# A change to a kernel

A Trainium2 kernel in Tile. Each change is traced through the code before it is run; then its result is given, and at the end why.

## The inputs

From the reference program:

~~~python
D_MODEL = 1024
BATCH = 1
SEQ = 4096
DEPTH = 1
D_MIX = D_MODEL
HEAD_DIM = 64
N_HEADS = 8
N_KV_HEADS = 2
Q_PER_KV = N_HEADS // N_KV_HEADS
D_ATTN = N_HEADS * HEAD_DIM
D_KV = N_KV_HEADS * HEAD_DIM
WINDOW = 128
BLOCK = 128
N_GM_GROUPS = 8
GM_GROUP_DIM = 64
D_GM = N_GM_GROUPS * GM_GROUP_DIM
CHUNK = 128
D_IN = D_ATTN + 2 * D_KV + D_ATTN + 3 * D_GM
EPS = 1e-6
NEG_INF = -1e30
kernel_name = "hymba_style_bidir_attn_gmlp_hybrid"
_first_inputs = setup_inputs
_narrow_inputs = setup_inputs
_drawn_inputs = setup_inputs
def setup_inputs(seed: int = 0) -> dict:
    key = jax.random.key(seed)
    ks = jax.random.split(key, 12)
    f32 = jnp.float32
    x = jax.random.normal(ks[0], (BATCH, SEQ, D_MODEL), f32)
    c = jax.random.normal(ks[1], (BATCH, D_MODEL), f32)
    w_ada = jax.random.normal(ks[2], (DEPTH, D_MODEL, 3 * D_MODEL), f32) * D_MODEL ** -0.5
    b_ada = jax.random.normal(ks[3], (DEPTH, 3 * D_MODEL), f32) * 0.02
    norm_gain = 1.0 + 0.01 * jax.random.normal(ks[4], (DEPTH, D_MODEL), f32)
    w_in = jax.random.normal(ks[5], (DEPTH, D_MODEL, D_IN), f32) * D_MODEL ** -0.5
    q_gain = 1.0 + 0.01 * jax.random.normal(ks[6], (DEPTH, HEAD_DIM), f32)
    k_gain = 1.0 + 0.01 * jax.random.normal(ks[7], (DEPTH, HEAD_DIM), f32)
    sink = jax.random.normal(ks[8], (DEPTH, N_HEADS), f32) * 0.5
    w_s = jax.random.normal(ks[9], (DEPTH, N_GM_GROUPS, CHUNK, CHUNK), f32) * (0.5 * CHUNK ** -0.5)
    b_s = 1.0 + 0.01 * jax.random.normal(ks[10], (DEPTH, N_GM_GROUPS, CHUNK), f32)
    w_out = jax.random.normal(ks[11], (DEPTH, D_MIX, D_MODEL), f32) * D_MIX ** -0.5
    return {"x": x, "c": c, "w_ada": w_ada, "b_ada": b_ada, "norm_gain": norm_gain,
            "w_in": w_in, "q_gain": q_gain, "k_gain": k_gain, "sink": sink,
            "w_s": w_s, "b_s": b_s, "w_out": w_out}
def setup_inputs(seed=0):
    import zlib
    import numpy as np
    out = dict(_first_inputs(seed))
    spreads = {}
    factors = {'norm_gain': 8.0, 'q_gain': 8.0, 'k_gain': 8.0, 'sink': 8.0, 'b_s': 8.0}
    for name, (base, spread) in spreads.items():
        noise = np.random.default_rng([zlib.crc32(name.encode()), seed]).standard_normal(out[name].shape)
        drawn = base * np.exp(spread * noise) if base else spread * noise
        out[name] = __import__('jax').numpy.asarray(drawn.astype(out[name].dtype))
    for name, factor in factors.items():
        out[name] = (out[name] * factor).astype(out[name].dtype)
    return out
def setup_inputs(seed=0):
    out = dict(_narrow_inputs(seed))
    wider = {'norm_gain': 3.51, 'q_gain': 6.61, 'k_gain': 7.17, 'b_s': 6.65}
    for name, times in wider.items():
        mean = out[name].mean()
        out[name] = (mean + times * (out[name] - mean)).astype(out[name].dtype)
    return out
def setup_inputs(seed=0):
    import zlib
    import numpy as np
    out = dict(_drawn_inputs(seed))
    spreads = {}
    factors = {}
    for name, (base, spread) in spreads.items():
        noise = np.random.default_rng([zlib.crc32(name.encode()), seed]).standard_normal(out[name].shape)
        drawn = base * np.exp(spread * noise) if base else spread * noise
        out[name] = __import__('jax').numpy.asarray(drawn.astype(out[name].dtype))
    for name, factor in factors.items():
        out[name] = (out[name] * factor).astype(out[name].dtype)
    return out
~~~

## The kernel

This version passes the check below. Parts that the changes do not touch are left out, as marked.

~~~python
import math
from contextlib import ExitStack
import concourse.bass as bass
import concourse.tile as tile
from concourse import mybir
from concourse.masks import make_identity
F32 = mybir.dt.float32
F32R = mybir.dt.float32r
AF = mybir.ActivationFunctionType
ALU = mybir.AluOpType
AX = mybir.AxisListType
PSUM = bass.MemoryType.PSUM
DRAM = bass.MemoryType.DRAM
P = 128
S = 4096
D = 1024
KC = D // P
NB = S // P
NH = 8
NKV = 2
QPK = NH // NKV
HD = 64
NG = 8
DA = NH * HD
DKV = NKV * HD
DG = NG * HD
C1 = 2 * DA + 2 * DKV
C2 = 3 * DG
EPS = 1e-6
MASKED = -1e34
TUNE = dict(pin0=4, pin1=4, pinx=1, pinb=1, sqb=2, gfb=3, pk=3, pq=0, pg=0, bg0=4, vm=[[], ["v0", "v1", "v2", "v3",
            "v4"], ["v5", "v6", "v7"]], wv0=0.145, wvd=0.15, vx=0.2,
            silu=0.45, ksplit=2, sb=["q1", "g0", "g1", "q0", "q2", "g2"], ch0=28, load=0.02, split=0.0,
            stats=0.525, bg=0.1, qk0=0.08, qkd=0.035, pt0=0.485, ptd=0.0715, pvlag=0.31, trg=0.5,
            fin=0.99, trk=0.93, trq=0.9, order="kqg", unch=0, hp2=30, hpx=0, qeng="V")
def body(tc, x, xT, c, cT, w_adaT, b_adaT, w_gate, b_gate, ngT, w_in, q_gain, k_gain, sink, wsT, bsT, w_out, out):
    nc = tc.nc
    V, A, G, T = nc.vector, nc.scalar, nc.gpsimd, nc.tensor
# ... lines 39 to 45 stand in the diff
    chained = [False]
    def pe(ins):
        if chained[0]:
            tc.keep_in_program_order(ins)
    def mm(ps, lhsT, rhs, start, stop):
        pe(T.matmul(ps, lhsT, rhs, start=start, stop=stop))
    def tr(ps, src):
        pe(T.transpose(ps, src, ident))
    def flat(t):
        return t.rearrange("p a b -> p (a b)")
    ident = const.tile([P, P], F32, name="ident")
    ones = const.tile([P, P], F32, name="ones")
    mhalf = const.tile([P, 16], F32, name="mhalf")
    rstd = const.tile([P, NB], F32, name="rstd")
    gcol = const.tile([P, KC], F32, name="gcol")
# ... lines 61 to 66 left out
    def rsqrt_mean(dst, src, n, width):
        V.tensor_scalar(dst, src, 1.0 / n, EPS, ALU.mult, ALU.add)
        G.tensor_tensor(dst, dst, mhalf[:, :width], ALU.pow)
    def proj_ops(ps, n, xh, xl, wh, wl, c0, first=True, last=True):
        def one(k, j):
            l, r = ((xh, wh), (xh, wl), (xl, wh))[j]
            mm(ps[:, :n], l[k] if isinstance(l, list) else l[:, k], r[k][:, c0 : c0 + n], first and k == 0 and j == 0, last and k == KC - 1 and j == 2)
        return [[(lambda k=k, j=j: one(k, j)) for j in range(3)] for k in range(KC)]
    def split_x(pool, xr, b, eng, bufs=2, pin=False):
        xh = pool.tile([P, KC, P], F32R, tag="xh", name=f"xh{b}", bufs=bufs)
        xl = pool.tile([P, KC, P], F32R, tag="xl", name=f"xl{b}", bufs=bufs)
        A.copy(xh, xr)
        ins = eng.tensor_tensor(xl, xr, xh.bitcast(F32), ALU.subtract)
        if pin:
            tc.keep_in_program_order(ins)
        return xh, xl
    def load_xT(pool, b, bufs=2, tail=False):
# ... lines 84 to 86 left out
    ps_mm, ps_s, ps_t, ps_o = (
        ctx.enter_context(tc.tile_pool(name=f"ps_{t}", bufs=2, space=PSUM)) for t in ("mm", "s", "t", "o")
# ... lines 89 to 96 left out
    base = ctx.enter_context(tc.tile_pool(name="base", bufs=1))
    right = ExitStack()
    wr = right.enter_context(tc.tile_pool(name="w1", bufs=1, side="right"))
    CA = DA + 2 * DKV
    w1h, w1l, wgh, wgl = [], [], [], []
    for k in range(KC):
        w1h.append(wr.tile([P, CA], F32R, name=f"w1h{k}"))
        w1l.append(wr.tile([P, CA], F32R, name=f"w1l{k}"))
    for k in range(KC):
        wgh.append(base.tile([P, DA], F32R, tag=f"h{k}", name=f"wgh{k}"))
        wgl.append(base.tile([P, DA], F32R, tag=f"l{k}", name=f"wgl{k}"))
    bias1 = base.tile([P, C1], F32, tag="bias1", name="bias1")
    ap = base
# ... lines 110 to 112 left out
    kgain = cp.tile([P, HD], F32, name="kgain")
# ... lines 114 to 116 left out
    for j in range(NKV):
        G.memset(kT[j][1][HD:].bitcast(F32), 0.0)
# ... lines 119 to 125 left out
    def load_tok(b, pool=None):
        d = blk[b]
        xt = (pool or ap).tile([P, D], F32, tag="xtok", name=f"xtok{b}", bufs=1)
        ins = nc.sync.dma_start(xt, x[b * P : (b + 1) * P])
        if b >= NS and TUNE["pinx"]:
            tc.keep_in_program_order(ins)
        d["xt"] = xt
    def stats1(b):
        xt = blk[b]["xt"]
        A.activation(xt, xt, AF.Square, accum_out=rstd[:, b : b + 1])
        rsqrt_mean(rstd[:, b : b + 1], rstd[:, b : b + 1], D, 1)
    def split1(b):
        blk[b]["xh"], blk[b]["xl"] = split_x(ap, blk[b]["xr"], b, G, pin=TUNE["pin0"] <= b <= TUNE["pin1"])
    def post(b, n, ps):
        {"k": post_kv, "q": post_q, "g": post_g}[n](b, ps)
    def main1(b, n, ps, done):
# ... lines 142 to 146 left out
        fs = [f for kk in proj_ops(ps, w, blk[b]["xh"], blk[b]["xl"], wh, wl, c0) for f in kk]
# ... lines 148 to 151 left out
    def mains1(i):
        parts = []
        if NS <= i < NB:
            parts = [(i, n) for n in TUNE["order"]]
        if i == NB - 1:
            parts.remove((i, "g"))
        if i == NB:
            parts = [(NB - 1, "g")]
        if i >= NB:
            parts += [(f, "f") for f in TUNE["vm"][i - NB]]
# ... lines 162 to 169 left out
    NC = 4
    NF = 8
    xs, w2, vfs = {}, {}, {}
    raws2, n_split = {}, {"x": 0, "v": 0}
    fill = [f for part in TUNE["vm"] for f in part]
    last_use = {int(f[1]): n for n, f in enumerate(fill)}
    def load_v(b):
        if b < NF:
            raws2[b] = load_xT(base, b, tail=True)
    def split_v(b):
        while n_split["x"] < NF and (n_split["x"] < 2 or last_use[n_split["x"] - 2] < b):
            n = n_split["x"]
            xs[n] = split_x(base, raws2[n], f"{n}v", G)
            n_split["x"] += 1
            load_v(n + 2)
    def split_wf(upto):
        while n_split["v"] < min(upto, KC // 2):
            n_split["v"] += 1
            split_w2(n_split["v"] - 1)
    def evac_v(b, ps):
# ... lines 190 to 202 stand in the diff
        box = {}
        def start():
            split_v(fill.index(f))
            split_wf(KC)
            box["f"] = [q for kk in proj_ops(ps, DG, *xs[b], *w2["v"], 0) for q in kk]
        def end():
            evac_v(b, ps)
            split_v(fill.index(f) + 1)
        ops = [(0, start)] + [(216, lambda n=n: box["f"][n]()) for n in range(3 * KC)]
        return ops + [(0, end)]
    with tc.tile_pool(name="start", bufs=1) as st:
        scb = st.tile([P, D], F32, name="scb")
        qgain = st.tile([P, HD], F32, name="qgain")
        make_identity(nc, ident)
        V.memset(ones, 1.0)
        V.memset(mhalf, -0.5)
        for h in range(NH):
            G.memset(pow2[:, h : h + 1], float(2 ** (h + 1)))
        G.memset(pow2[:, NH:], 1.0)
        nc.sync.dma_start(scb, c.to_broadcast([P, D]))
        A.activation(scb, scb, AF.Silu)
        nc.sync.dma_start(scolg, cT)
        A.activation(scolg, scolg, AF.Silu)
# ... lines 226 to 228 left out
        def ada_col(part, k, dst):
            w = st.tile([P, D], F32, tag="wada", name=f"wada{part}_{k}", bufs=4)
            r0 = part * D + k * P
# ... lines 232 to 242 left out
        def start_x(b):
            blk[b] = {}
            if b < 2:
                blk[b]["xh"], blk[b]["xl"] = split_x(base, xr0 if b == 0 else load_xT(base, b), b, V if b == 0 else G)
            else:
                xh, xl = [], []
                for i in range(2):
                    t = [base.tile([P, KC // 2, P], (F32, F32R, F32R)[j], tag=("ph", "ph", "pl")[j], name=f"x2{i}{j}", bufs=4)
                         for j in range(3)]
                    nc.sync.dma_start(t[0], xT[b][:, i * KC // 2 : (i + 1) * KC // 2])
                    A.copy(t[1], t[0])
                    G.tensor_tensor(t[2], t[0], t[1].bitcast(F32), ALU.subtract)
                    xh += [t[1][:, k] for k in range(KC // 2)]
                    xl += [t[2][:, k] for k in range(KC // 2)]
                blk[b]["xh"], blk[b]["xl"] = xh, xl
            blk[b]["ops"] = [
                proj_ops(pss[b, n], w, blk[b]["xh"], blk[b]["xl"], wh, wl, c0, n != "k" or b != 1, n != "k" or b != 0)
# ... lines 260 to 262 left out
        def masks():
            tmp = st.tile([P, D], F32, tag="xtok", name="tmp", bufs=1)
            jmp, tmpd = tmp[:, :P], tmp[:, P : 4 * P].rearrange("p (r i) -> p r i", r=3)
            G.iota(jmp, pattern=[[1, P]], base=0, channel_multiplier=-1, allow_small_or_imprecise_dtypes=True)
            tc.keep_in_program_order(V.tensor_scalar_add(tmpd[:, 0], jmp, -128.0))
            G.affine_select(out=tmpd[:, 0], in_=tmpd[:, 0], compare_op=ALU.is_ge, fill=MASKED, base=0,
                            pattern=[[1, P]], channel_multiplier=-1)
            tc.keep_in_program_order(V.tensor_scalar_mul(tmpd[:, 1], jmp, -1.0))
            tc.keep_in_program_order(V.tensor_tensor(tmpd[:, 1], tmpd[:, 1], jmp, ALU.min))
            tc.keep_in_program_order(V.tensor_scalar(tmpd[:, 2], jmp, -1.0, -128.0, ALU.mult, ALU.add))
            G.affine_select(out=tmpd[:, 2], in_=tmpd[:, 2], compare_op=ALU.is_ge, fill=MASKED, base=0,
# ... lines 274 to 278 left out
        def bias_step(k):
            ada_col(0, k, shift)
            sk, (raw, rawg) = shift[:, k : k + 1], raws[k]
            V.tensor_add(sk, sk, bada[:, 0, k : k + 1])
            if k == 0:
                V.tensor_scalar_mul(bias1[:, :CA], raw, sk)
                A.activation(bias1[:, CA:], rawg, AF.Copy, scale=sk)
            else:
                V.scalar_tensor_tensor(bias1[:, :CA], raw, sk, bias1[:, :CA], ALU.mult, ALU.add)
                t = base.tile([P, 2, DA], F32, tag="qT", name=f"tb{k}", bufs=2)[:, 0]
                A.activation(t, rawg, AF.Copy, scale=sk)
                G.tensor_tensor(bias1[:, CA:], bias1[:, CA:], t, ALU.add)
        xr0 = None
        def scale_step(k):
# ... lines 293 to 296 left out
            raw = st.tile([P, CA], F32, tag="raw", name=f"w1raw{k}", bufs=4)
            tag, bufs = ("th", 1) if k % 4 == 3 else ("gf", 3)
            rawg = base.tile([P, DA], F32, tag=tag, name=f"wgraw{k}", bufs=bufs)
            raws.append((raw, rawg))
            nc.sync.dma_start(raw, w_in[k * P : (k + 1) * P, :CA])
            if k == 0:
                xr0 = load_xT(base, 0)
            nc.sync.dma_start(rawg, w_in[k * P : (k + 1) * P, CA:C1])
            A.activation(w1h[k], raw, AF.Copy, scale=gk)
            if k == 0:
                start_x(0)
            A.activation(wgh[k], rawg, AF.Copy, scale=gk)
        scale_step(0)
        for k in range(KC):
            (raw, rawg), gk = raws[k], gcol[:, k : k + 1]
            if k + 1 < KC:
                scale_step(k + 1)
            V.scalar_tensor_tensor(w1l[k], raw, gk, w1h[k].bitcast(F32), ALU.mult, ALU.subtract)
            t = base.tile([P, DA], F32, tag="qf", name=f"tg{k}", bufs=2)
            G.tensor_scalar(t, rawg, gk, 1.0, ALU.mult, ALU.mult)
            G.tensor_tensor(wgl[k], t, wgh[k].bitcast(F32), ALU.subtract)
# ... lines 318 to 330 left out
            for b in range(NS - (k == 0 or k == KC - 1)):
                for kk in (0, 1) if b == NS - 1 and k == 1 else (k,):
                    for g in blk[b]["ops"]:
                        for f in g[kk]:
                            f()
        nc.sync.dma_start(qgain, q_gain.to_broadcast([P, HD]))
        nc.sync.dma_start(kgain, k_gain.to_broadcast([P, HD]))
        nc.sync.dma_start(sinkb, sink.to_broadcast([P, NH]))
        for i, g in enumerate(blk[NS - 1]["ops"]):
            for f in g[KC - 1]:
                f()
            if i == 0:
                T.matmul(pk2[:, W2:], ones, bias1[:, DA : DA + W2], start=True, stop=True)
                A.copy(bias1[:, DA : DA + W2], pk2[:, W2:])
        V.scalar_tensor_tensor(kgain, kgain, 1.0 / math.sqrt(HD), qgain, ALU.mult, ALU.mult)
        V.tensor_scalar_mul(nsink, sinkb, -1.0)
    hq = p1.enter_context(tc.tile_pool(name="q1", bufs=1, reuse_waits="tile"))
    hp = p1.enter_context(tc.tile_pool(name="h1", bufs=2, reuse_waits="tile"))
    def alloc_qk(b):
        d = blk[b]
        if "ss" not in d:
            d["ss"] = hp.tile([P, NH + NKV], F32, tag="ss", name=f"ss{b}")
            d["sq"] = hq.tile([P, NH + NKV, HD], F32, tag="sq", name=f"sq{b}", bufs=TUNE["sqb"])
    def post_kv(b, pk):
# ... lines 355 to 357 left out
        kvf = hq.tile([P, 2, NKV, HD], F32, tag="kvf", name=f"kvf{b}", bufs=2)
# ... lines 359 to 361 left out
        A.activation(d["sq"][:, NH:], kvf[:, 0], AF.Square)
        d["done"] = d.get("done", 0) + 1
        v = kvf[:, 1]
        vs = hp.tile([P, NKV, 2, HD], F32R, tag="vs", name=f"vs{b}", bufs=5)
        A.mul(vs[:, :, 0], v, 0.5)
        V.scalar_tensor_tensor(vs[:, :, 1], v, 0.5, vs[:, :, 0].bitcast(F32), ALU.mult, ALU.subtract)
# ... lines 368 to 373 left out
    def post_q(b, pq):
        d = blk[b]
        rs = rstd[:, b : b + 1]
        qf = base.tile([P, NH, HD], F32, tag="qf", name=f"qf{b}", bufs=2)
        V.scalar_tensor_tensor(flat(qf), pq, rs, bias1[:, :DA], ALU.mult, ALU.add)
# ... lines 379 to 384 left out
    def rnorm(b, c0, c1):
        sq, ss = blk[b]["sq"][:, c0:c1], blk[b]["ss"][:, c0:c1]
        V.tensor_reduce(ss, sq, axis=AX.X, op=ALU.add)
# ... lines 388 to 398 left out
    def norm_k(b):
        d = blk[b]
        ss, k = d["ss"], d["k"]
        E = G if b < TUNE["pk"] else V
        E.tensor_mul(k, k, ss[:, NH:].unsqueeze(2).to_broadcast([P, NKV, HD]))
        E.tensor_mul(k, k, kgain.unsqueeze(1).to_broadcast([P, NKV, HD]))
    def norm_q(b):
        d = blk[b]
        ss, qf = d["ss"], d["q"]
# ... lines 408 to 413 left out
    def tr_k(b):
        pt = ps_t.tile([P, P], F32, tag="t", name=f"pkT{b}")
        tr(pt, flat(blk[b]["k"]))
        for j in range(NKV):
            src = pt[j * HD : (j + 1) * HD]
# ... lines 419 to 422 left out
    def tr_q(b):
# ... lines 424 to 429 left out
        for e in range(2):
            src = pt[e * HD : (e + 1) * HD]
# ... lines 432 to 466 left out
        A.activation(t, t, AF.Exp, bias=m[:, i : i + 1], scale=-1.0, accum_out=d["den", j][:, i : i + 1])
# ... lines 468 to 519 left out
    def bg_bias2(n):
        k, t = divmod(n, 3)
# ... lines 522 to 525 left out
        ins = nc.sync.dma_start(w, w_in[k * P : (k + 1) * P, C1 + c0 : C1 + c0 + 512])
        if TUNE["pinb"]:
            tc.keep_in_program_order(ins)
# ... lines 529 to 533 left out
    def end_bias2(t):
# ... lines 535 to 537 left out
        A.copy(acc, pb)
    def sides1(i):
        s = []
        def add(pos, f):
            s.append((pos, len(s), f))
        if 5 <= i + 2 < NB:
            add(TUNE["load"], lambda: load1(i + 2))
        if NS < i + 1 < NB:
# ... lines 546 to 554 left out
        if 0 <= a < NB:
            for b in range(NB):
# ... lines 557 to 562 left out
            for n, (j, q) in enumerate(seq):
# ... lines 564 to 567 left out
        if i == NB - 1:
# ... lines 569 to 572 left out
        if i == NB:
# ... lines 574 to 576 left out
        if i <= NB:
# ... lines 578 to 580 left out
    def run_iter(i):
# ... lines 582 to 585 left out
        for cst, f in ops:
            while side and side[0][0] * total <= t:
                side.pop(0)[2]()
# ... lines 589 to 592 left out
    def end_bias1(c0, w):
        pb = ps_mm.tile([P, 512], F32, tag="mm", name=f"pb1_{c0}")
        mm(pb[:, :w], ones, bias1[:, c0 : c0 + w], True, True)
        A.copy(bias1[:, c0 : c0 + w], pb[:, :w])
# ... lines 597 to 602 left out
    for kk in proj_ops(pss[2, "g"], DA, blk[2]["xh"], blk[2]["xl"], wgh, wgl, 0):
        for f in kk:
# ... lines 605 to 614 left out
    vr = None
    pending = list(range(KC // 2))
    loaded = {}
    def load_w2():
        if not pending:
            return
        k2 = pending.pop(0)
        name = f"w2raw{k2}"
        c0 = C1 + DG
        if k2 == 1:
            raw = []
            for j in range(2):
                raw.append(base.tile([P, DG], F32, tag="bgw", name=f"{name}_{j}", bufs=2))
                nc.sync.dma_start(raw[j], w_in[(2 * k2 + j) * P : (2 * k2 + j + 1) * P, c0 : c0 + DG])
        else:
            if k2 == 0:
                t = base.tile([P, D], F32, tag="xtok", name=name, bufs=1).rearrange("p (k c) -> p k c", k=2)
            else:
                t = vr.tile([P, 2, DG], F32, tag="raw2", name=name, bufs=3)
            raw = [t[:, j] for j in range(2)]
            src = w_in[2 * k2 * P : (2 * k2 + 2) * P, c0 : c0 + DG]
            nc.sync.dma_start(t, src.rearrange("(k p) c -> p k c", p=P))
        loaded[k2] = raw
    def split_w2(k2):
        raw = loaded.pop(k2)
        for j in range(2):
# ... lines 641 to 643 left out
            r = raw[j]
            if j == 0:
                V.tensor_scalar_mul(h, r, gk)
                V.scalar_tensor_tensor(l, r, gk, h.bitcast(F32), ALU.mult, ALU.subtract)
            else:
                G.tensor_scalar(r, r, gk, 1.0, ALU.mult, ALU.mult)
                A.copy(h, r)
                G.tensor_tensor(l, r, h.bitcast(F32), ALU.subtract)
        load_w2()
    for i in range(NS, NB + LAG):
        chained[0] = TUNE["ch0"] < i < NB + TUNE["unch"]
        run_iter(i)
        if i == NB - 1:
            right.close()
            vr = right.enter_context(tc.tile_pool(name="w2v", bufs=1, side="right", reuse_waits="tile"))
            w2["v"] = [[vr.tile([P, DG], F32R, tag=f"{t}{k}", name=f"w2v{t}{k}") for k in range(KC)] for t in "hl"]
# ... lines 660 to 664 left out
    pp = p2.enter_context(tc.tile_pool(name="pp", bufs=1, reuse_waits="tile"))
    H = KC // 2
    NP = NB // 2
    ORDER = (("A11", "B11", "X"), ("S2", "T2", "Y"), ("S3", "T3", "Z"), ("S1", "T1", "Y"), ("A12", "B21", "X"),
             ("S4", "B22", "Y"), ("A22", "T4", "Z"))
    SETS = tuple(m for _, m, _ in ORDER)
    wts, staged, raw3, opnd, sums3, banks, E, chunk = {}, {}, {}, {}, {}, {}, {}, {}
    gate = []
    def operand(pool, n, tag, bufs):
        o = pool.tile([P, 2, H, P], F32R, tag=tag, name=f"o{n}", bufs=bufs)
        opnd[n] = o[:, 0], o[:, 1]
    for n in ("A11", "S2"):
        operand(pp, n, f"o{n}", 1)
    for n in ("S1", "S2"):
        sums3[n] = pp.tile([P, 512], F32, name=f"sum{n}")
    ts = []
    for i, t in enumerate(("qf", "qf", "gf", "th", "qT", "qT", "gf", "ph", "pl", "ph", "pl", "ph", "pl", "ph")):
        n = {"qf": 2, "gf": 3, "th": 1, "qT": 2, "ph": 4, "pl": 4}[t]
        if t == "qT":
            q = base.tile([P, 2, 512], F32R, tag=t, name=f"wst{i}", bufs=n)
            ts += [q[:, 0], q[:, 1]]
        else:
            ts.append(base.tile([P, 512], F32R, tag=t, name=f"wst{i}", bufs=n))
    wts["T3"], wts["T1"] = (ts[:4], ts[4:8]), (ts[8:12], ts[12:])
    for e, t, n in (("uA", "bgw", 2), ("gs0", "bgw", 2), ("yb0", "gf", 3), ("yb1", "pl", 4)):
        E[e] = base.tile([P, 512], F32, tag=t, name=f"e_{e}", bufs=n)
    t4raw = [E["uA"], E["gs0"], E["yb0"], E["yb1"]]
    def split2(b):
# ... lines 693 to 702 stand in the diff
        for kk in proj_ops(ps, DG, *xs[b], *w2["v"], 0):
# ... lines 704 to 717 stand in the diff
            for gi in range(2):
                g = 2 * g2 + gi
                for i, (l, r) in enumerate(((wsh, vh), (wsh, vl), (wsl, vh))):
                    mm(ps[:, gi], l[:, g], flat(r[:, g]), i == 0, i == 2)
            sv = pb.tile([P, NC, 2, HD], F32, tag="sv", name=f"svt{b0}_{g2}", bufs=3)
# ... lines 723 to 743 stand in the diff
            mm(ps, ones, gate[0][:, cs], True, True)
            V.tensor_tensor(gate[0][:, cs], ps, w[:, cs], ALU.add)
    def hl_w(m, k, src, eng):
        h, l = wts[m][0][k], wts[m][1][k]
        A.copy(h, src)
# ... lines 749 to 755 stand in the diff
            for i, m in enumerate(("B11", "T2")):
                wts[m] = [[base.tile([P, 512], F32R, tag=f"{t}{H * i + j}", name=f"w{m}{t}{j}") for j in range(H)] for t in "hl"]
        chunk["ug"] = []
        for kk in (k, k + H):
            t = load_ug(kk)
            A.activation(t, t, AF.Copy, scale=gcol[:, kk : kk + 1])
            chunk["ug"].append(t)
    def sums_w(ra, rb, t):
        V.tensor_tensor(t[:, 0], ra[:, 1], ra[:, 0], ALU.subtract)
        V.tensor_tensor(t[:, 1], rb[:, 1], t[:, 0], ALU.subtract)
        V.tensor_tensor(ra[:, 1], rb[:, 1], ra[:, 1], ALU.subtract)
    def ug_sums(k):
        ra, rb = chunk["ug"]
        t = vr.tile([P, 2, DG], F32, tag="raw2", name=f"ugsum{k}", bufs=3)
        sums_w(ra, rb, t)
        V.tensor_tensor(t4raw[k], rb[:, 0], t[:, 1], ALU.subtract)
        hl_w("B11", k, ra[:, 0], G)
        chunk["t"] = t
    def ug_split(k):
        ra, t = chunk["ug"][0], chunk["t"]
        hl_w("T1", k, t[:, 0], G)
        hl_w("T2", k, t[:, 1], V)
        hl_w("T3", k, ra[:, 1], G)
    def ug_direct(k, t):
        gk = gcol[:, k + H : k + H + 1]
        h, l = (wts["B21"][a][k] for a in range(2))
        A.activation(h, t[:, 0], AF.Copy, scale=gk)
# ... lines 783 to 806 stand in the diff
        staged[m, i] = t
    def split_wm(m, i):
        t = staged.pop((m, i))
        for j in range(2):
            hl_w(m, 2 * i + j, t[:, j], (V, G)[j])
    def load3(p):
        for i in range(2):
            if p < NP:
                nc.sync.dma_start(raw3[p % 2][i], xT[2 * p + i])
            else:
                for h in range(2):
                    nc.sync.dma_start(raw3[p % 2][i][:, H * h : H * h + H], yT[2 * (p - NP) + i][h])
        if p < NP:
            nc.sync.dma_start(gate[0][:, D:], rT[:, 2 * p * P : 2 * (p + 1) * P].to_broadcast([P, 2 * P]))
    def norm3(p):
        if p < NP:
            for i, eng in enumerate((V, G)):
                r = raw3[p % 2][i]
                eng.tensor_tensor(r, r, gate[0][:, D + i * P : D + (i + 1) * P].unsqueeze(1).to_broadcast([P, KC, P]), ALU.mult)
    def quarters(p):
        r = raw3[p % 2]
        return {f"A{i + 1}{h + 1}": flat(r[i][:, H * h : H * h + H]) for i in range(2) for h in range(2)}
    def sum3(p, names):
        q = quarters(p) | sums3
        for n in names:
            a, b, op = {"S1": ("A21", "A22", ALU.add), "S2": ("S1", "A11", ALU.subtract),
                        "S3": ("A11", "A21", ALU.subtract), "S4": ("A12", "S2", ALU.subtract)}[n]
            G.tensor_tensor(sums3[n], q[a], q[b], op)
    def prep3(p, i):
        n = ORDER[i][0]
        src = (quarters(p) | sums3)[n]
        h, l = opnd[n]
        A.copy(flat(h), src)
        V.tensor_tensor(flat(l), src, flat(h).bitcast(F32), ALU.subtract)
    def prod3(p, i):
        n, m, z = ORDER[i]
        if i < 3:
            pool, t = {"X": (ps_mm, "mm"), "Y": (ps_o, "o"), "Z": (ps_s, "s")}[z]
            banks[z] = pool.tile([P, 512], F32, tag=t, name=f"o{z}{p}")
        ps, (xh, xl), (wh, wl) = banks[z], opnd[n], wts[m]
        for k in range(H):
            for j, (l, r) in enumerate(((xh, wh), (xh, wl), (xl, wh))):
                pe(T.matmul(ps, l[:, k], r[k], start=i < 3 and k == 0 and j == 0, stop=k == H - 1 and j == 2,
# ... lines 850 to 856 stand in the diff
        def times_sv(gs, sv):
            A.activation(gs, gs, AF.Silu)
            G.tensor_tensor(gs, gs, sv, ALU.mult)
        if i == 0:
            V.tensor_tensor(p1, X, bias2[:, 2 * DG :], ALU.add)
# ... lines 862 to 869 stand in the diff
            times_sv(gs1, E["sv1"])
        if i == 4:
            V.tensor_tensor(uA, X, bias2[:, :DG], ALU.add)
        if i == 5:
            V.tensor_tensor(gs0, Y, p1, ALU.add)
            times_sv(gs0, E["sv0"])
            V.tensor_tensor(uA, uA, gs0, ALU.mult)
        if i == 6:
            V.tensor_tensor(uB, Z, uB, ALU.add)
            V.tensor_tensor(uB, uB, gs1, ALU.mult)
    def tr_y(p):
        for c, n in enumerate(("uA", "uB")):
            pt = ps_t.tile([P, 4, P], F32, tag="t", name=f"yT{p}_{c}")
            for i in range(4):
                tr(pt[:, i], E[n][:, i * P : (i + 1) * P])
            y = E[f"yb{c}"]
            A.copy(y, flat(pt))
            nc.scalar.dma_start(yT[2 * p + c][1], y.rearrange("p (a b) -> p a b", a=4))
    XQ = (("gs0", "sv0", "gs1", "sv1"), ("uA", "uB", "yb0", "yb1"))
    def load_x3(p):
        for n in range(4):
            i, h = divmod(n, 2)
            r0 = (2 * (p - NP) + i) * P
            nc.sync.dma_start(E[XQ[p % 2][n]], x[r0 : r0 + P, h * 512 : (h + 1) * 512])
    def post_out(p, i):
        p1, u2, u4 = E["p1"], gate[0][:, :512], gate[0][:, 512:D]
        x11, x12, x21, x22 = (E[n] for n in XQ[p % 2])
        z = None
        if i == 0:
            A.copy(p1, banks["X"])
            G.tensor_tensor(x12, x12, p1, ALU.add)
        if i == 1:
            V.tensor_tensor(u2, banks["Y"], p1, ALU.add)
            G.tensor_tensor(x21, x21, u2, ALU.add)
        if i == 3:
            V.tensor_tensor(u4, banks["Y"], p1, ALU.add)
            G.tensor_tensor(x22, x22, u4, ALU.add)
            z, dst, b, h = "Z", x22, 1, 1
        if i == 4:
            z, dst, b, h = "X", x11, 0, 0
        if i == 5:
            z, dst, b, h = "Y", x12, 0, 1
        if i == 6:
            z, dst, b, h = "Z", x21, 1, 0
        if z:
            V.tensor_tensor(dst, banks[z], dst, ALU.add)
            r0 = (2 * (p - NP) + b) * P
            nc.sync.dma_start(out[r0 : r0 + P, h * 512 : (h + 1) * 512], dst)
    pbs = ExitStack()
    pb = pbs.enter_context(tc.tile_pool(name="pb", bufs=1, reuse_waits="tile"))
    wsh = pb.tile([P, NG, P], F32R, name="wsh")
    wsl = pb.tile([P, NG, P], F32R, name="wsl")
    bs = pb.tile([P, NG], F32, name="bs")
# ... lines 923 to 942 stand in the diff
            pt = ps_t.tile([P, P], F32, tag="t", name="prT")
# ... lines 944 to 961 stand in the diff
        if b == 15:
            end_gate()
# ... lines 964 to 977 stand in the diff
    for n, t, bufs in (("S3", "xh", 2), ("S1", "xl", 2), ("A12", "xh", 2), ("S4", "xl", 2), ("A22", "xtok", 1)):
        operand(base, n, t, bufs)
# ... lines 980 to 1008 stand in the diff
                for n in ("S3", "S4"):
                    sums3[n] = pc.tile([P, 512], F32, name=f"sum{n}")
# ... lines 1011 to 1044 stand in the diff
def kernel(x, c, w_ada, b_ada, norm_gain, w_in, q_gain, k_gain, sink, w_s, b_s, w_out):
    import numpy as np
    import concourse.bacc as bacc
    from concourse.bass_utils import run_bass_kernel_spmd
    def cols(a, n):
        return np.ascontiguousarray(np.asarray(a).reshape(n, KC, P).transpose(2, 0, 1))
    x = np.asarray(x).reshape(S, D)
    w_ada = np.asarray(w_ada).reshape(D, 3 * D)
    b_ada = np.asarray(b_ada).reshape(3, D)
    arrays = {
        "x": np.ascontiguousarray(x),
        "xT": np.ascontiguousarray(x.reshape(NB, P, KC, P).transpose(0, 3, 2, 1)),
        "c": np.ascontiguousarray(np.asarray(c).reshape(1, D)),
        "cT": cols(c, 1).reshape(P, KC),
        "w_adaT": np.ascontiguousarray(w_ada[:, : 2 * D].T),
        "b_adaT": cols(b_ada[:2], 2),
        "w_gate": np.ascontiguousarray(w_ada[:, 2 * D :]),
        "b_gate": np.ascontiguousarray(b_ada[2:3]),
        "ngT": cols(norm_gain, 1).reshape(P, KC),
        "w_in": np.ascontiguousarray(np.asarray(w_in).reshape(D, C1 + C2)),
        "q_gain": np.ascontiguousarray(np.asarray(q_gain).reshape(1, HD)),
        "k_gain": np.ascontiguousarray(np.asarray(k_gain).reshape(1, HD)),
        "sink": np.ascontiguousarray(np.asarray(sink).reshape(1, NH)),
        "wsT": np.ascontiguousarray(np.asarray(w_s).reshape(NG, P, P).transpose(2, 0, 1)),
        "bsT": np.ascontiguousarray(np.asarray(b_s).reshape(NG, P).T),
        "w_out": np.ascontiguousarray(np.asarray(w_out).reshape(D, D)),
    }
    nc = bacc.Bacc("TRN2", target_bir_lowering=False, num_devices=1)
    args = [
        nc.dram_tensor(n, a.shape, mybir.dt.from_np(a.dtype), kind="ExternalInput").ap() for n, a in arrays.items()
    ]
    args.append(nc.dram_tensor("out", (S, D), F32, kind="ExternalOutput").ap())
# ... lines 1077 to 1079 left out
    return r.results[0]["out"].reshape(1, S, D)
~~~

## The check

Each version is built for the chip and then run in the instruction-level simulator with its race detector on. The run must end, and the outputs must be finite and agree with the reference within bounds. A version can fail by a data race, a semaphore race, a deadlock, NaN or inf, wrong values, a read of memory that it has not written, or a refusal by the build. The simulator fills memory that was never written with NaN and refuses most reads of bytes that still belong to an earlier tile. Tile gives a tile its slot at its first write; tiles of one tag take their slots in the order in which the code first writes them, while other ready work may be reordered; a deadlock over slots is found when the kernel is built.

## Change 1, to the kernel above

~~~diff
--- before.py
+++ after.py
@@ -39,7 +39,7 @@
     ctx = ExitStack()
     const = ctx.enter_context(tc.tile_pool(name="const", bufs=1))
     dram = ctx.enter_context(tc.tile_pool(name="dram", bufs=1, space=DRAM))
-    svB = [dram.tile([P, DG], F32, name=f"sv{b}") for b in range(NB)]
+    svB = [dram.tile([4, P, DG], F32, name=f"sv{b}") for b in range(NB // 4)]
     rT = dram.tile([1, S], F32, name="rT")
     yT = [[dram.tile([P, 4, P], F32, name=f"yT{b}_{h}") for h in range(2)] for b in range(NB)]
     wB = {m: dram.tile([P, KC // 2, 512], F32, name=f"wB_{m}") for m in ("B11", "T2", "T3", "T1", "B21", "B22", "T4")}
@@ -190,13 +190,6 @@
         pool, tag, bufs = (base, f"h{b}", 1) if NC <= b < NF else (vr, "vf", NC)
         vfs[b] = pool.tile([P, NG, HD], F32, tag=tag, name=f"vf{b}", bufs=bufs)
         V.scalar_tensor_tensor(flat(vfs[b]), ps, rstd[:, b : b + 1], bias2[:, DG : 2 * DG], ALU.mult, ALU.add)
-    def norm_v(b, sq):
-        vf = vfs[b]
-        A.activation(sq, vf, AF.Square)
-        ss = base.tile([P, NG], F32, tag="ssv", name=f"ssv{b}", bufs=4)
-        V.tensor_reduce(ss, sq, axis=AX.X, op=ALU.add)
-        rsqrt_mean(ss, ss, HD, NG)
-        V.tensor_mul(vf, vf, ss.unsqueeze(2).to_broadcast([P, NG, HD]))
     def main_f(f):
         b = int(f[1])
         ps = ps_mm.tile([P, 512], F32, tag="mm", name=f"pv2_{b}")
@@ -693,10 +686,8 @@
         raw = load_xT(base, b)
         xh = base.tile([P, KC, P], F32R, tag="xh", name=f"xh{b}", bufs=2)
         xl = base.tile([P, KC, P], F32R, tag="xl", name=f"xl{b}", bufs=2)
-        for i, eng in enumerate((G, V)):
-            k = slice(i * H, (i + 1) * H)
-            A.copy(xh[:, k], raw[:, k])
-            eng.tensor_tensor(xl[:, k], raw[:, k], xh[:, k].bitcast(F32), ALU.subtract)
+        A.copy(xh, raw)
+        G.tensor_tensor(xl, raw, xh.bitcast(F32), ALU.subtract)
         xs[b] = xh, xl
     def proj2(b):
         ps = bank("mo", f"pv2_{b}")
@@ -704,14 +695,25 @@
             for f in kk:
                 f()
         evac_v(b, ps)
-    def norm2(b):
-        sq = base.tile([P, D], F32, tag="xtok", name=f"sqv{b}", bufs=1)
-        norm_v(b, sq[:, :DG].rearrange("p (g d) -> p g d", g=NG))
+    def norm_a(b):
+        sq = base.tile([P, 2, NG, HD], F32, tag="xtok", name=f"sqv{b}", bufs=1)
+        ss = base.tile([P, 2 * NG], F32, tag="ssv", name=f"ssv{b}", bufs=2)
+        for i in range(2):
+            A.activation(sq[:, i], vfs[b + i], AF.Square)
+            V.tensor_reduce(ss[:, i * NG : (i + 1) * NG], sq[:, i], axis=AX.X, op=ALU.add)
+        rsqrt_mean(ss, ss, HD, 2 * NG)
+        sss[b] = ss
+    def norm_b(b):
+        ss = sss.pop(b)
+        for i in range(2):
+            vf = vfs[b + i]
+            V.tensor_mul(vf, vf, ss[:, i * NG : (i + 1) * NG].unsqueeze(2).to_broadcast([P, NG, HD]))
     def hl_v(b):
-        c = b % NC
-        vf = vfs.pop(b)
-        A.copy(vh[:, :, c], vf)
-        V.tensor_tensor(vl[:, :, c], vf, vh[:, :, c].bitcast(F32), ALU.subtract)
+        for n in (b, b + 1):
+            c = n % NC
+            vf = vfs.pop(n)
+            A.copy(vh[:, :, c], vf)
+            V.tensor_tensor(vl[:, :, c], vf, vh[:, :, c].bitcast(F32), ALU.subtract)
     def mix(b0):
         for g2 in range(NG // 2):
             ps = ps_s.tile([P, 2, NC * HD], F32, tag="s", name=f"sv{b0}_{g2}")
@@ -723,21 +725,21 @@
             for gi in range(2):
                 g = 2 * g2 + gi
                 A.activation(sv[:, :, gi], ps[:, gi].rearrange("p (c e) -> p c e", c=NC), AF.Identity, bias=bs[:, g : g + 1])
-            for c in range(NC):
-                nc.scalar.dma_start(svB[b0 + c][:, g2 * P : (g2 + 1) * P], sv[:, c].rearrange("p a e -> p (a e)"))
+            nc.scalar.dma_start(svB[b0 // NC][:, :, g2 * P : (g2 + 1) * P].rearrange("c t e -> t c e"),
+                                sv.rearrange("p c a e -> p c (a e)"))
     def bg_gate(k):
         if k == 0:
             gate.append(base.tile([P, C1], F32, tag="bias1", name="gate"))
         g = gate[0][:, :D]
         w = vr.tile([P, D], F32, tag="raw2", name=f"wg{k}", bufs=3)
-        nc.sync.dma_start(w, w_gate[k * P : (k + 1) * P])
+        tc.keep_in_program_order(nc.sync.dma_start(w, w_gate[k * P : (k + 1) * P]))
         if k == 0:
             V.tensor_scalar_mul(g, w, scolg[:, 0:1])
         else:
             V.scalar_tensor_tensor(g, w, scolg[:, k : k + 1], g, ALU.mult, ALU.add)
     def end_gate():
         w = vr.tile([P, D], F32, tag="raw2", name="bgate", bufs=3)
-        nc.sync.dma_start(w, b_gate.to_broadcast([P, D]))
+        tc.keep_in_program_order(nc.sync.dma_start(w, b_gate.to_broadcast([P, D])))
         for i in range(2):
             cs = slice(i * 512, (i + 1) * 512)
             ps = ps_t.tile([P, 512], F32, tag="t", name=f"gps{i}")
@@ -749,7 +751,8 @@
         eng.tensor_tensor(l, src, h.bitcast(F32), ALU.subtract)
     def load_ug(k):
         t = vr.tile([P, 2, DG], F32, tag="raw2", name=f"ugraw{k}", bufs=3)
-        nc.sync.dma_start(t, w_in[k * P : (k + 1) * P, C1:].rearrange("p (t c) -> p t c", t=3)[:, 0::2])
+        tc.keep_in_program_order(
+            nc.sync.dma_start(t, w_in[k * P : (k + 1) * P, C1:].rearrange("p (t c) -> p t c", t=3)[:, 0::2]))
         return t
     def ug_rows(k):
         if k == 0:
@@ -783,24 +786,31 @@
         V.scalar_tensor_tensor(l, t[:, 0], gk, h.bitcast(F32), ALU.mult, ALU.subtract)
         G.tensor_scalar(t[:, 1], t[:, 1], gk, 1.0, ALU.mult, ALU.mult)
         hl_w("B22", k, t[:, 1], G)
-    def wo_rows(k):
-        chunk["r"] = []
-        for kk in (k, k + H):
-            t = vr.tile([P, 2, 512], F32, tag="raw2", name=f"woraw{kk}", bufs=3)
-            tc.keep_in_program_order(nc.sync.dma_start(flat(t), w_out[kk * P : (kk + 1) * P]))
-            V.tensor_mul(flat(t), flat(t), gate[0][:, :D])
-            chunk["r"].append(t)
-    def wo_sums(k):
+    def wo_step(k, n):
+        if n == 0:
+            chunk["r"] = []
+            for kk in (k, k + H):
+                t = vr.tile([P, 2, 512], F32, tag="raw2", name=f"woraw{kk}", bufs=3)
+                tc.keep_in_program_order(nc.sync.dma_start(flat(t), w_out[kk * P : (kk + 1) * P]))
+                chunk["r"].append(t)
+            return
         ra, rb = chunk["r"]
-        t = vr.tile([P, 2, 512], F32, tag="raw2", name=f"wosum{k}", bufs=3)
-        sums_w(ra, rb, t)
-        for m, src in (("B11", ra[:, 0]), ("T1", t[:, 0]), ("T2", t[:, 1]), ("T3", ra[:, 1]), ("B21", rb[:, 0]), ("B22", rb[:, 1])):
-            nc.sync.dma_start(wB[m][:, k], src)
-        chunk["t4"] = (rb[:, 0], t[:, 1])
-    def wo_last(k):
-        b21, t2 = chunk["t4"]
-        V.tensor_tensor(b21, b21, t2, ALU.subtract)
-        nc.sync.dma_start(wB["T4"][:, k], b21)
+        if n < 3:
+            r = chunk["r"][n - 1]
+            tc.keep_in_program_order(V.tensor_mul(flat(r), flat(r), gate[0][:, :D]))
+        if n == 3:
+            t = chunk["t"] = vr.tile([P, 2, 512], F32, tag="raw2", name=f"wosum{k}", bufs=3)
+            V.tensor_tensor(t[:, 0], ra[:, 1], ra[:, 0], ALU.subtract)
+            V.tensor_tensor(t[:, 1], rb[:, 1], t[:, 0], ALU.subtract)
+        if n == 4:
+            t = chunk["t"]
+            V.tensor_tensor(ra[:, 1], rb[:, 1], ra[:, 1], ALU.subtract)
+            for m, src in (("B11", ra[:, 0]), ("T1", t[:, 0]), ("T2", t[:, 1]), ("T3", ra[:, 1]), ("B21", rb[:, 0]), ("B22", rb[:, 1])):
+                nc.sync.dma_start(wB[m][:, k], src)
+        if n == 5:
+            V.tensor_tensor(rb[:, 0], rb[:, 0], chunk["t"][:, 1], ALU.subtract)
+            nc.sync.dma_start(wB["T4"][:, k], rb[:, 0])
+    WO = {4: 0, 9: 1, 11: 2, 13: 3, 16: 4, 18: 5}
     def stage_w(m, i):
         t = vr.tile([P, 2, 512], F32, tag="raw2", name=f"st{m}_{i}", bufs=3)
         nc.sync.dma_start(t, wB[m][:, 2 * i : 2 * i + 2])
@@ -850,7 +860,7 @@
                             skip_group_check=i >= 3))
     def sv3(p):
         for i in range(2):
-            nc.sync.dma_start(E[f"sv{i}"], svB[2 * p + i])
+            nc.sync.dma_start(E[f"sv{i}"], svB[2 * p // NC][(2 * p + i) % NC])
     def post_ug(p, i):
         p1, uA, uB, gs0, gs1 = (E[n] for n in ("p1", "uA", "uB", "gs0", "gs1"))
         X, Y, Z = (banks.get(n) for n in "XYZ")
@@ -862,8 +872,6 @@
         if i == 1:
             V.tensor_tensor(uB, Y, p1, ALU.add)
             G.tensor_tensor(uB, uB, bias2[:, DG : 2 * DG], ALU.add)
-        if i == 2:
-            sv3(p)
         if i == 3:
             V.tensor_tensor(gs1, Y, p1, ALU.add)
             V.tensor_tensor(gs1, Z, gs1, ALU.add)
@@ -923,20 +931,25 @@
     vh = pb.tile([P, NG, NC, HD], F32R, name="vh")
     vl = pb.tile([P, NG, NC, HD], F32R, name="vl")
     rrow = pb.tile([NB, P], F32, name="rrow")
+    sss = {}
     split2(NF)
-    for b in range(NC):
-        norm2(b)
-        hl_v(b)
+    for b in range(0, NF, 2):
+        norm_a(b)
+        norm_b(b)
+        if b < NC:
+            hl_v(b)
     wsr = vr.tile([P, D], F32, tag="raw2", name="wsr", bufs=3)
     wsr3 = wsr.rearrange("p (g t) -> p g t", g=NG)
     nc.sync.dma_start(wsr3, wsT)
     nc.sync.dma_start(bs, bsT)
     A.copy(wsh, wsr3)
     G.tensor_tensor(wsl, wsr3, wsh.bitcast(F32), ALU.subtract)
-    hl_next = NC
+    direct = {}
     for b in range(NF, NB):
         if b + 1 < NB:
             split2(b + 1)
+        if b == NB - 1:
+            load3(0)
         proj2(b)
         if b == NF:
             mix(0)
@@ -944,18 +957,17 @@
             tr(pt[:NB], rstd)
             A.copy(rrow, pt[:NB])
             nc.scalar.dma_start(rT.rearrange("o (b t) -> (o b) t", t=P), rrow)
-            for n in range(NC, NF):
-                norm2(n)
+            for n in range(NC, NF, 2):
                 hl_v(n)
-        if b == NF + 2:
+        if b == NF + 1:
             mix(NC)
-            for n in (NF, NF + 1):
-                hl_v(n)
-        if b >= NF + NC and b % NC == 0:
-            mix(b - NC)
-        norm2(b)
-        if b >= NF + 2:
-            hl_v(b)
+        if b > NF + NC and b % NC == 1:
+            mix(b - NC - 1)
+        if b % 2:
+            norm_a(b - 1)
+        elif b > NF:
+            norm_b(b - 2)
+            hl_v(b - 2)
         if 11 <= b < 15:
             bg_gate(2 * (b - 11))
             bg_gate(2 * (b - 11) + 1)
@@ -964,14 +976,17 @@
         if 16 <= b < 28:
             (ug_rows, ug_sums, ug_split)[(b - 16) % 3]((b - 16) // 3)
         if b == NB - 3:
-            direct = {k: load_ug(k + H) for k in range(3)}
+            direct.update((k, load_ug(k + H)) for k in range(2))
         if b == NB - 2:
             raw3[0] = [base.tile([P, KC, P], F32, tag="xraw", name=f"r3_0{i}", bufs=2) for i in range(2)]
-            load3(0)
-            norm3(0)
-            sum3(0, ("S1", "S2"))
-            prep3(0, 0)
+            t = vr.tile([P, 2, 512], F32, tag="raw2", name="sum34", bufs=3)
+            sums3["S3"], sums3["S4"] = t[:, 0], t[:, 1]
+    norm3(0)
+    sum3(0, ("S1", "S2", "S3", "S4"))
+    prep3(0, 0)
     prep3(0, 1)
+    norm_b(NB - 2)
+    hl_v(NB - 2)
     V.tensor_tensor(bias2[:, DG : 2 * DG], bias2[:, :DG], bias2[:, 2 * DG :], ALU.subtract)
     for n in ("p1", "uB", "gs1", "sv1"):
         E[n] = vr.tile([P, 512], F32, tag="vf", name=f"e_{n}", bufs=NC)
@@ -980,29 +995,27 @@
     for i, m in enumerate(("B21", "B22")):
         wts[m] = [[vr.tile([P, 512], F32R, tag=f"{t}{H * i + j}", name=f"w{m}{t}{j}") for j in range(H)] for t in "hl"]
     todo = [(m, i) for m in SETS for i in range(2)]
-    for p in range(2 * NP):
-        if p and p + 1 < 2 * NP:
-            if p > NP:
-                load_x3(p + 1)
-            norm3(p + 1)
-            sum3(p + 1, ("S1", "S2", "S3", "S4"))
-        if p == NP - 3:
+    LAST = 2 * 7 * NP
+    for t in range(LAST):
+        p, i = divmod(t, 7)
+        if t == 7 * (NP - 3):
             for _ in range(3):
                 stage_w(*todo.pop(0))
-        for i in range(7):
-            prod3(p, i)
-            if i == 1 and 0 < p <= NP:
-                tr_y(p - 1)
-            (post_ug if p < NP else post_out)(p, i)
-            if i == 3 and p and p + 2 < 2 * NP:
-                load3(p + 2)
-            if 1 <= p < 13 and i == 4:
-                (wo_rows, wo_sums, wo_last)[(p - 1) % 3]((p - 1) // 3)
-            if p == 0 and i == 1:
-                for k in range(H):
-                    if k == 1:
-                        direct[3] = load_ug(3 + H)
+        prod3(p, i)
+        if i == 1 and 0 < p <= NP:
+            tr_y(p - 1)
+        (post_ug if p < NP else post_out)(p, i)
+        if p == 0:
+            if i < 2:
+                for k in range(2 * i, 2 * i + 2):
                     ug_direct(k, direct[k])
+                if i == 0:
+                    direct.update((k, load_ug(k + H)) for k in range(2, 4))
+                prep3(0, i + 2)
+            if i == 2:
+                for q in (4, 5, 6):
+                    prep3(0, q)
+            if i == 3:
                 mix(NB - NC)
                 pbs.close()
                 pc = p2.enter_context(tc.tile_pool(name="pc", bufs=1, reuse_waits="tile"))
@@ -1011,34 +1024,48 @@
                 E["sv0"] = pc.tile([P, 512], F32, name="e_sv0")
                 wts["T4"] = [[pc.tile([P, 512], F32R, name=f"wT4{t}{k}") for k in range(H)] for t in "hl"]
                 raw3[1] = [pc.tile([P, KC, P], F32, name=f"r3_1{i}") for i in range(2)]
-                sum3(0, ("S3", "S4"))
-                for q in range(2, 7):
-                    prep3(0, q)
+                load3(1)
+                sv3(0)
                 for k in range(H):
-                    hl_w("T4", k, t4raw[k], G)
-                load3(1)
-            if p == 0:
-                if i == 2:
-                    norm3(1)
-                    sum3(1, ("S1", "S2", "S3", "S4"))
-                    for q in range(3):
-                        prep3(1, q)
-                if i > 2:
-                    prep3(1, i)
-                if i == 4:
-                    load3(2)
-            elif p + 1 < 2 * NP:
-                prep3(p + 1, i)
-            n = 7 * (p - NP + 1) + i - 2
-            if 0 <= n < 7:
-                for q in range(2):
-                    split_wm(SETS[n], q)
-                    if todo:
-                        stage_w(*todo.pop(0))
-            if p == NP - 1 and i == 6:
-                load_x3(NP)
-            if p == NP and i == 2:
-                load_x3(NP + 1)
+                    hl_w("T4", k, t4raw[k], (V, G)[k % 2])
+            if i == 4:
+                norm3(1)
+                load3(2)
+                sum3(1, ("S1", "S2", "S3", "S4"))
+            if i == 5:
+                prep3(1, 0)
+                prep3(1, 1)
+            if i == 6:
+                for q in (2, 3, 4):
+                    prep3(1, q)
+        else:
+            if t + 5 < LAST:
+                prep3(*divmod(t + 5, 7))
+            if p + 1 < 2 * NP:
+                if i == 0:
+                    norm3(p + 1)
+                    sum3(p + 1, ("S1", "S2"))
+                if i == 1:
+                    sum3(p + 1, ("S3", "S4"))
+                    if p > NP:
+                        load_x3(p + 1)
+            if i == 1 and p < NP:
+                sv3(p)
+            if i == 3 and p + 2 < 2 * NP:
+                load3(p + 2)
+        k, n = divmod(t - 7, 21)
+        if 0 <= k < H and n in WO:
+            wo_step(k, WO[n])
+        n = t - 7 * (NP - 1) - 2
+        if 0 <= n < 7:
+            for q in range(2):
+                split_wm(SETS[n], q)
+                if todo:
+                    stage_w(*todo.pop(0))
+        if t == 7 * NP - 1:
+            load_x3(NP)
+        if t == 7 * NP + 2:
+            load_x3(NP + 1)
     p2.close()
     right.close()
     ctx.close()
~~~

### Trace

1. Hunks in order, without judgement.
 - `svB` becomes eight DRAM tiles `[4, P, DG]` in place of 32.
 - `norm_v` is removed.
 - `split2` makes `xh`/`xl` with one A copy and one G subtract.
 - `norm2` becomes paired `norm_a`/`norm_b`: tag `xtok` as `[P, 2, NG, HD]`, tag `ssv` as `[P, 16]` with two buffers, dict `sss`. `hl_v` handles two blocks.
 - `mix` stores through one DMA per `g2`.
 - `bg_gate`, `end_gate` and `load_ug` pin their loads.
 - `wo_rows`/`wo_sums`/`wo_last` become `wo_step` with the table `WO`.
 - `sv3` indexes the new `svB`; `if i == 2: sv3(p)` leaves `post_ug`.
 - The phase-2 loop over `b` is re-timed; `sum34` takes a `raw2` slot; `load3(0)` moves to b = 31.
 - The last phase becomes one loop over `t`, with new places for `prep3`, `sum3`, `mix(28)`, `pc`, `sv3` and `load3`.

2. `svB` shape and the new store. The destination is `svB[b0 // NC][:, :, g2 * P : (g2 + 1) * P].rearrange("c t e -> t c e")`, shape [128, 4, 128]. The source `sv.rearrange("p c a e -> p c (a e)")` has `sv` as [128, 4, 2, 64], hence [128, 4, 128] with dim 0 the partitions. The later SBUF steps stay inside a row, as the Trainium skill's SBUF page requires. Reader: `svB[2 * p // NC][(2 * p + i) % NC]`. At p = 1 it reads block 0, entries 2 and 3; at p = 15 block 7, entries 2 and 3. These match blocks 2p and 2p + 1.

3. Normalisation pairs and the `vf` slots (four). Do the tiles free in time? Before the loop, pairs 0 and 2 run `norm_a`, `norm_b`, `hl_v`, releasing tiles 0 to 3; pairs 4 and 6 are only normalised, and live in `h4` to `h7`. At b = 8 `proj2(8)` takes a slot, `mix(0)` runs, then `hl_v(4)` and `hl_v(6)`. At b = 9 `mix(4)`, then `norm_a(8)`. At b = 10 `norm_b(8)` and `hl_v(8)` release 8 and 9. At b = 12 `proj2(12)` needs tile 8's slot, free since b = 10. The last trip b = 31 runs `norm_a(30)`; `norm_b(NB - 2)` and `hl_v(NB - 2)` follow the loop. `sss` holds at most one pair at a time, so two `ssv` buffers suffice. `vf` closes.

4. `mix` order against `vh`/`vl`. `b > NF + NC and b % NC == 1` fires at 13, 17, 21, 25, 29 with 8, 12, 16, 20, 24. For `mix(8)` the writers `hl_v(8)` (b = 10) and `hl_v(10)` (b = 12) come first, and `hl_v(12)` overwrites column 0 only at b = 14. `mix(28)` stands in the last loop. All eight groups occur once, each after its writers.

5. `raw2`, three slots. The `ug_*` groups end at b = 27. At b = 29 `direct.update(... range(2))` loads two tiles, and `sum34`, first written by `sum3(0, ...)` after the loop, takes the third. At t = 0 `ug_direct(0)` and `ug_direct(1)` read the two tiles before `load_ug` of 6 and 7 fills those slots. `sum34` is last read by `prep3(0, 5)` at t = 2; from t = 3 `sums3["S3"]` names a `pc` tile. The first `wo_step` is at t = 7 + 4 = 11. No slot waits on a release that stands later in the code.

6. `wo_step`. `divmod(t - 7, 21)`: k = 0 loads at t = 11, multiplies at 16 and 18, sums at 20 and 23, T4 at 25. k = 3 ends at 7 + 63 + 18 = 88. `stage_w` begins at 7 * 13 = 91. Each k uses two loads and one sum, three slots, and the next k loads at n = 4 after the previous n = 18. `wB` is full before its first read.

7. Operand timing at p = 0. `prod3(0, 2)` needs S3, made at t = 0; `prod3(0, 3)` needs S1, made at t = 1; A12, S4 and A22 are made at t = 2. T4 is split at t = 3, before `prod3(0, 6)`. B21 and B22 are complete at t = 1. For p = 1, indices 0 to 4 are prepared at t = 5 and 6, and t = 7, 8 give `divmod(12, 7)` = (1, 5) and (1, 6). At t = 9 it is (2, 0), after `norm3(2)` at t = 7. `prep3(1, 5)` reads S4 at t = 7, and `sum3(2, ("S3", "S4"))` rewrites it at t = 8.

8. `load3` against `gate[0][:, D:]` and `raw3`. `load3(0)` at b = 31 follows the allocation at b = 30 and the `rT` store at b = 8. `norm3(0)` follows the loop; `load3(1)` at t = 3; `norm3(1)` at t = 4 stands before `load3(2)`. For middle p, `norm3(p + 1)` at i = 0 precedes `load3(p + 2)` at i = 3, and the last `quarters(p)` read is at t = 7p + 1 at most. This closes.

9. The removed `sv3(p)` in `post_ug`. Who now writes `E["sv0"]` and `E["sv1"]` before they are read? The only writer of the pair is `sv3`, `nc.sync.dma_start(E[f"sv{i}"], ...)`. Previously it ran at i = 2, ahead of both.

10. Middle trip p = 1: `if i == 1 and p < NP: sv3(p)` issues at t = 8, and `post_ug(1, 3)` reads at t = 10. Correct for every p from 1 to 15, and the previous block's reads at i = 3 and i = 5 are past.

11. First trip p = 0. The `i == 1` call sits in the `else` of `if p == 0`, so it does not run. The p = 0 call is in `if i == 3:`, as `load3(1)` then `sv3(0)`. The statement order at t = 3 is `prod3(p, i)`, then `(post_ug if p < NP else post_out)(p, i)`, and only then `if p == 0:`. So `post_ug(0, 3)` executes `times_sv(gs1, E["sv1"])`, whose `G.tensor_tensor(gs, gs, sv, ALU.mult)` reads `E["sv1"]` before `sv3(0)` is traced.

12. Could something else have filled that tile? `E["sv1"]` is a fresh `vr.tile([P, 512], ..., tag="vf", name="e_sv1")` made after the `b` loop. `XQ` names `sv1` as well, but `load_x3(NP)` first runs at t = 111. `mix(28)` writes `svB`, not `E`. Tile orders accesses as traced, so the later DMA becomes a write after that read and cannot supply it. No earlier write exists, so at the read the tile has no slot of its own, and those bytes would be the old `vf` tile's.

13. `E["sv0"]` is created in the `pc` block at t = 3, written by `sv3(0)` there, and read at t = 5. Only `sv1` is affected.

14. Weighing. Slots, `mix` order, `wo_step` and the operand schedule close by hand. The read of `E["sv1"]` at p = 0, i = 3 precedes its only writer in program order, on every schedule. It is expected to surface as a read of a tile never written, ahead of any comparison of values; a builder refusal of the same read is the lesser alternative.

Verdict before the run: it reads memory that it has not written, or goes out of bounds (chance of passing: 3 in 100).

### Result

The version read memory that it had not written, or went out of bounds.

~~~text
RuntimeError: Attempt to read data for sbuf tensor e_sv1_11331 (id: 1724) accessed memory that's potentially conflicting with
  - vf31_11301 (line 191, 
~~~

## Trying a fix

Step 11 found this fault. The message, cut after `line 191,`, names its tile: `e_sv1_11331` is read while its bytes may belong to `vf31_11301`. A repair must load `E["sv1"]` before `post_ug(0, 3)`; `E["sv0"]` exists only once `pc` opens, so with `pc` left where it is the pair must be split.

~~~diff
--- before.py
+++ after.py
@@ -1014,4 +1014,5 @@
                 prep3(0, i + 2)
             if i == 2:
+                nc.sync.dma_start(E["sv1"], svB[0][1])
                 for q in (4, 5, 6):
                     prep3(0, q)
@@ -1026,5 +1027,5 @@
                 raw3[1] = [pc.tile([P, KC, P], F32, name=f"r3_1{i}") for i in range(2)]
                 load3(1)
-                sv3(0)
+                nc.sync.dma_start(E["sv0"], svB[0][0])
                 for k in range(H):
                     hl_w("T4", k, t4raw[k], (V, G)[k % 2])
~~~

`svB[0]` is complete after `mix(0)`. At t = 2 the load gives `sv1` its `vf` slot, released by `hl_v(NB - 2)`, before the read at t = 3; `sv0` is loaded at t = 3 and read at t = 5. `gs1` now takes its slot after `sv1`, but four tiles still share four slots. The remaining risk is a second fault that the early stop hid, such as `mix(28)` sharing `ps_s` with the live bank Z. Passing is likely. Chance of passing: 88 in 100.

The patched version passed the check.

The run confirms the cause and bears out the forecast: no second fault showed in the simulator; the patched version was not run on a chip. The patch cures the fault. It moves the load of `sv1` from t = 3 to t = 2, ahead of its reader, and gives up only the single `sv3(0)` call: the first trip's block numbers are now written out by hand. `sv3` with an argument that picks the block would serve as well.

## Why change 1 failed

The rule comes from the check's statement: a version can fail by reading a tile before its own first write, whether its bytes still belong to an earlier tile (most such reads are refused) or were never written.

Before the change, `if i == 2: sv3(p)` in `post_ug` protected every trip, the first included, because the loads were traced one product ahead of the first `times_sv`.

By the code a chip would be harmed: `gs1` of token block 1 would be multiplied by leftover v values instead of the mixed ones (not run).

The trace in hindsight. Steps 9 to 12 decided it, with step 11 giving the order inside t = 3. By the code, step 9's "only writer of the pair", repeated as "its only writer" in step 14, is too wide: `load_x3` also writes both tiles through `XQ`, as step 12 says of `sv1`. Its first call is at t = 111, so the finding stands. Recounted: `load_x3(NP)` at 7 * 16 - 1 = 111, the last `wo_step` at 88 against `stage_w` at 91, `mix` trips 13 to 29, and `prep3(p, 6)` at 7p + 1 for p from 1 on (at t = 2 for p = 0) all hold. The pass of the patched version shows that slots, `mix` order, `wo_step` and the remaining schedule stand together in the simulator, though no run tested any of these hunks alone. Step 13's finding that only `sv1` was affected agrees with the patch, which leaves the load of `sv0` at t = 3. Step 12's remark that the tile has no slot of its own is a guess at the builder; the message does show it sharing bytes with an old `vf` tile.

To carry over. When a load is moved out of a consumer function into the driving loop, check each special-cased trip separately (here the first): find whether the load is traced before or after the call that reads the tile, for each tile the load fills.
